# A change to a kernel

A Trainium2 kernel in raw Bass. Each change is traced through the code before it is run; then its result is given, and at the end why.

## The inputs

From the reference program:

~~~python
D_MODEL = 1024
BATCH = 1
SEQ = 1024
DEPTH = 1
N_HEADS = 8
HEAD_DIM = 64
V_HEAD_DIM = 2 * HEAD_DIM
ATTN_QK_WIDTH = 2 * N_HEADS * HEAD_DIM
ATTN_V_WIDTH = N_HEADS * V_HEAD_DIM
Q_BLOCK = 128
POOL_WINDOWS = (2, 4, 8, 16)
POOL_GROUPS = len(POOL_WINDOWS)
POOL_GROUP_DIM = 128
POOL_WIDTH = POOL_GROUPS * POOL_GROUP_DIM
N_BRANCHES = 2
IN_WIDTH = 2 * ATTN_QK_WIDTH + ATTN_V_WIDTH + POOL_WIDTH + N_BRANCHES * D_MODEL
PEER_HEADS = 8
PEER_KEYS = 128
PEER_EXPERTS = PEER_KEYS * PEER_KEYS
PEER_QUERY_DIM = 256
PEER_HALF = PEER_QUERY_DIM // 2
PEER_TOPK = 16
PEER_CHUNK = 128
DN_ALPHA = (2.0 * DEPTH) ** 0.25
DN_BETA = (8.0 * DEPTH) ** -0.25
LN_EPS = 1e-5
kernel_name = "hybrid_diffattn_pool_peer_deepnorm"
_drawn_inputs = setup_inputs
def setup_inputs(seed: int = 0) -> dict:
    key = jax.random.key(seed)
    ks = jax.random.split(key, 22)
    n = lambda k, shape, s: jax.random.normal(k, shape, jnp.float32) * s
    L, D = DEPTH, D_MODEL
    return {
        "x": n(ks[0], (BATCH, SEQ, D), 1.0),
        "w_in": n(ks[1], (L, D, IN_WIDTH), D ** -0.5),
        "b_gate": n(ks[2], (L, N_BRANCHES * D), 0.01),
        "lambda_q1": n(ks[3], (L, HEAD_DIM), 0.1),
        "lambda_k1": n(ks[4], (L, HEAD_DIM), 0.1),
        "lambda_q2": n(ks[5], (L, HEAD_DIM), 0.1),
        "lambda_k2": n(ks[6], (L, HEAD_DIM), 0.1),
        "subln_g": 1.0 + n(ks[7], (L, V_HEAD_DIM), 0.02),
        "w_attn_proj": n(ks[8], (L, ATTN_V_WIDTH, D), ATTN_V_WIDTH ** -0.5 * DN_BETA),
        "pool_w": n(ks[9], (L, POOL_GROUPS, POOL_GROUP_DIM, POOL_GROUP_DIM), POOL_GROUP_DIM ** -0.5),
        "pool_scale": 1.0 + n(ks[10], (L, POOL_WIDTH), 0.02),
        "w_pool_proj": n(ks[11], (L, POOL_WIDTH, D), POOL_WIDTH ** -0.5 * DN_BETA),
        "w_out": n(ks[12], (L, D, D), D ** -0.5 * DN_BETA),
        "ln1_g": 1.0 + n(ks[13], (L, D), 0.02),
        "ln1_b": n(ks[14], (L, D), 0.01),
        "peer_wq": n(ks[15], (L, D, PEER_HEADS * PEER_QUERY_DIM), D ** -0.5),
        "peer_subkeys": n(ks[16], (L, PEER_HEADS, 2, PEER_KEYS, PEER_HALF), PEER_HALF ** -0.5),
        "peer_u": n(ks[17], (L, PEER_EXPERTS, D), D ** -0.5),
        "peer_v": n(ks[18], (L, PEER_EXPERTS, D), DN_BETA),
        "ln2_g": 1.0 + n(ks[19], (L, D), 0.02),
        "ln2_b": n(ks[20], (L, D), 0.01),
    }
def setup_inputs(seed=0):
    import zlib
    import numpy as np
    out = dict(_drawn_inputs(seed))
    spreads = {}
    factors = {'b_gate': 7.396,
     'lambda_q1': 3.446,
     'lambda_k1': 2.922,
     'lambda_q2': 33.45,
     'subln_g': 4.057,
     'pool_scale': 3.931,
     'ln2_g': 8.029,
     'ln2_b': 16.718}
    for name, (base, spread) in spreads.items():
        noise = np.random.default_rng([zlib.crc32(name.encode()), seed]).standard_normal(out[name].shape)
        drawn = base * np.exp(spread * noise) if base else spread * noise
        out[name] = __import__('jax').numpy.asarray(drawn.astype(out[name].dtype))
    for name, factor in factors.items():
        out[name] = (out[name] * factor).astype(out[name].dtype)
    return out
~~~

## The kernel

This version passes the check below. Parts that the changes do not touch are left out, as marked.

~~~python
import itertools
from contextlib import ExitStack
import numpy as np
import concourse.bass as bass
from concourse import mybir
F32 = mybir.dt.float32
F32R = mybir.dt.float32r
I32 = mybir.dt.int32
U32 = mybir.dt.uint32
ACT = mybir.ActivationFunctionType
ALU = mybir.AluOpType
AX = mybir.AxisListType
P = 128
T = 1024
D = 1024
TT = T // P
DC = D // P
HALF = 512
H = 8
DH = 64
DV = 128
# ... lines 22 to 24 left out
NK = 128
TOPK = 16
# ... lines 27 to 30 left out
MASK = -1.0e30
# ... lines 32 to 38 left out
DIAGS = 4
NEG = -3.0e38
LEAD = 2
PE_AHEAD = 2
STEPS_AT = [2 if j < 5 else 1 if j < 13 else 0 for j in range(TOPK)]
NG = 2
GT = TT // NG
W = T // NG
PAD = 16
CA, CP = H, PG
# ... lines 49 to 56 stand in the diff
BASES = (-4000, 57)
LAND = 12
STEP = 6
NSTEP = H * GT
T_U = LAND
T_A = T_U + 4 * (NP + 3) + 2
T_B, BRANCH_LEN = T_A + 205, 9
# ... lines 64 to 67 left out
DO_EXP = (3, 5)
DO_MIX = (5, 6)
DO_TURN = (8, 7)
DO_VALUES = (11, 11)
DO_OSB = (12, 12)
DO_SQUARE = (13, 13)
# ... lines 74 to 85 stand in the diff
    return BASES[g] + T_B + BRANCH_LEN * n
def norm_at(g, n):
    return BASES[g] + T_N + NORM_LEN * n
def score_at(g, h):
    return SCORES_AT[g] + HEAD_LEN[g] * h
def stored_at(g, h):
# ... lines 92 to 100 left out
def merged(*streams):
    heads = [[next(stream, None), stream] for stream in streams]
    while True:
        live = [head for head in heads if head[0] is not None]
        if not live:
            return
        head = min(live, key=lambda item: item[0])
        yield head[0]
        head[0] = next(head[1], None)
# ... lines 110 to 119 left out
def by_vector(t):
    if not 24 <= t % SLOTS < SLOTS - 4 or t % 2 == 0:
        return False
    return step_at(1, 0) <= t < branch_at(1, 0) or (branch_at(1, 0) <= t < score_at(1, 0) and t % 4 == 1)
PE_SUMS = list(itertools.accumulate(0 if by_vector(t) else 1 for t in range(SLOTS * TT)))
DVE_SUMS = list(itertools.accumulate(1 if by_vector(t) else 0 for t in range(SLOTS * TT)))
BASED = [n for n in range(TT) if any(by_vector(t) for t in range(SLOTS * n, SLOTS * (n + 1)))]
# ... lines 127 to 131 left out
def build(nc, ctx, a, ident, k_scr, v_scr, b_scr, g_scr, y_scr, s_scr, out):
    at = Place(nc)
    x_s = [at("xh", 0, [P, DC, W], F32R), at("xl", 16, [P, DC, W], F32R)]
    w = [[at(f"wb{r}{s}", 64 + 8 * r + 4 * s, [P, DC, P], F32R) for s in range(2)] for r in range(2)]
    pooled = [[at(f"pooled{r}{s}", 48 + 4 * r + 2 * s, [P, W], F32R) for s in range(2)] for r in range(2)]
    pw_s = [at(f"pw{s}", 56 + 2 * s, [P, PG, P], F32R) for s in range(2)]
    pm_s = [at(f"pm{s}", 88 + 8 * s, [P, PG, W], F32R) for s in range(2)]
# ... lines 139 to 146 stand in the diff
    lam_t = at("lam_t", 144, [P, 2, DH])
    x_raw = [at("x_raw0", 16, [P, DC, W]), at("x_raw1", 0, [P, DC, W])]
    w_raw = [[at(f"w_raw0{k}", 105 + 4 * k, [P, DC, P]) for k in range(4)],
             [at(f"w_raw1{k}", 16 + 4 * k, [P, DC, P]) for k in range(3)]]
    q = [[at(f"q{g}{u}", (121, 28)[g] + 2 * u, [P, W]) for u in range(2)] for g in range(NG)]
    k_own = [[at(f"k{g}{u}", (125, 32)[g] + 2 * u, [P, W]) for u in range(2)] for g in range(NG)]
# ... lines 153 to 155 left out
    vT = [at(f"vT{g}", (133, 48)[g], [P, W]) for g in range(NG)]
    bias = [at(f"bias{g}", (135, 54)[g], [P, T]) for g in range(NG)]
    e = [[at(f"e0{u}", 139 + 4 * u, [P, 2, HALF]) for u in range(2)], [at("e1", 58, [P, 2, T])] * 2]
    p_a = [[at(f"a0{u}", 147 + 2 * u, [P, HALF]) for u in range(2)], [at("a1", 66, [P, T])] * 2]
# ... lines 160 to 162 left out
    o_all = [at("o0", 155, [P, H, W]), at("o1", 74, [P, H, W])]
    junk0 = at("junk0", 171, [P, DV])
    pad = [[at(f"pad{g}{i}", (80, 58)[g] + 2.25 * i, [P, PAD + W]) for i in range(3)] for g in range(NG)]
# ... lines 166 to 170 left out
    wo_1 = [at(f"wo_raw1{c}", 4 * c if c < 4 else 54 + 4 * (c - 4), [P, D]) for c in range(DC)]
    xs = [at(f"xs{g}", (48, 48)[g], [P, D]) for g in range(NG)]
    zn = [at(f"zn{g}", (52, 70)[g], [P, D]) for g in range(NG)]
    gb1 = [at(f"gb1{g}", (56, 90)[g], [P, 2, D]) for g in range(NG)]
    yT = [at(f"yT{g}", (32, 74)[g], [P, DC, W]) for g in range(NG)]
    wq = [[at(f"wq{g}{r}", (0, 40)[g] + 4 * r, [P, D]) for r in range(2)] for g in range(NG)]
# ... lines 177 to 182 left out
    ms, mhalf_a, neglam, o_gain, le, lexp, c2 = (st_a[:, 12:13], st_a[:, 13:14], st_a[:, 14:15], st_a[:, 15:16],
                                                 st_a[:, 16:18], st_a[:, 18:20], st_a[:, 20:21])
    tail = at("tail", 104.25, [P, PG, PAD])
    bg = at("bg", 104.5, [P, 2 * DC])
    psc = at("psc", 104.5625, [P, PG])
    count = at("count", 104.625, [P, PAD])
    icount = at("icount", 104.6875, [P, PAD], I32)
    st1 = at("st_c", 104.75, [P, 20])
    stats1, mv1, rstd1, nmr1, var1, mhalf1 = (st1[:, 0:12], st1[:, 12:14], st1[:, 14:15], st1[:, 15:16], st1[:, 16:17],
                                              st1[:, 17:18])
    ring = [at(f"ring{r}", 105 + 8 * r, [P, 2 * D]) for r in range(RING)]
# ... lines 194 to 205 left out
    ytok = [at(f"ytok{u}", 181 + 4 * u, [P, D]) for u in range(2)]
    z = at("z_e", 189, [P, D])
    yn = at("yn_e", 193, [P, D])
    gb = at("gb_e", 197, [P, 2, D])
# ... lines 210 to 216 left out
    i16 = at("i16", 205.8125, [P, TOPK])
    i16_raw = at("i16_raw", 205.875, [P, TOPK], I32)
    esum = at("esum", 206, [P, RH])
    st = at("st_e", 206.125, [P, 20])
    stats, mv, rstd, nmr, var, mhalf = (st[:, 0:12], st[:, 12:14], st[:, 14:15], st[:, 15:16], st[:, 16:17],
                                        st[:, 17:18])
    ps = [ctx.enter_context(nc.psum_tensor(f"w_ps{i}", [P, HALF], F32)) for i in range(4)]
    o_ps = [[ctx.enter_context(nc.psum_tensor(f"r_o{u}{half}", [P, HALF], F32)) for half in range(2)] for u in range(2)]
    def unit_bank(g, i):
        return ps[i % 2] if g == 0 else ps[0]
    def score_bank(g, wh):
        return o_ps[0][wh] if g == 0 else ps[1 + wh]
    def turn_bank(g, k):
        return ps[2 + k % 2] if g == 0 else ps[3]
    def value_bank(g):
        return o_ps[1][0] if g == 0 else ps[3]
    def out_bank(g):
        return o_ps[1][1] if g == 0 else ps[2]
    def sem(name):
        return ctx.enter_context(nc.semaphore("r_" + name))
    consts, lam_loaded, lam_exp, lam_step, bias_made, bias_in, small_in, pw_in = (
        sem("consts"), sem("lam_loaded"), sem("lam_exp"), sem("lam_step"), sem("bias_made"), sem("bias_in"),
        sem("small_in"), sem("pw_in"))
    x_in, x_hi, x_split = [sem(f"x_in{c}") for c in range(DC)], sem("x_hi"), sem("x_split")
    w_in, w_hi, w_split, unit, evac = ([sem(f"w_in{k}") for k in range(4)], sem("w_hi"), sem("w_split"), sem("unit"),
                                       sem("evac"))
    v_turned, v_copied, k_saved, v_saved, k_back, v_back = (
        sem("v_turned"), sem("v_copied"), [sem("k_saved0"), sem("k_saved1")], [sem("v_saved0"), sem("v_saved1")],
# ... lines 245 to 256 left out
    o_hi, o_split = sem("o_hi"), sem("o_split")
    c_in, c_hi, c_split, c_unit, gated, merge_done = ([sem("c_in0"), sem("c_in1")], sem("c_hi"), sem("c_split"),
                                                      sem("c_unit"), sem("gated"), sem("merge_done"))
    wo_in, wo_hi, wo_split, gb1_in = [sem(f"wo_in{c}") for c in range(DC)], sem("wo_hi"), sem("wo_split"), sem("gb1_in")
# ... lines 261 to 268 left out
    table = sem("table")
# ... lines 270 to 280 left out
    LAST_SLOT = SLOTS * TT
    def mt_of(n):
        return mt[n % 2]
    def w_count(g, i):
        return 16 * (i // 4 + 1) if g == 0 else 16 * (UNITS // 4 + i // 3 + 1)
    @block.sync
    def _(sp):
# ... lines 288 to 294 stand in the diff
                    else:
                        sp.wait_ge(unit, UNITS * g + i - n + 1)
                kind, j = SEQ[i]
                sp.dma_start(w_raw[g][i % n][:], a["w_in"][FIRST_OF[kind] + j]).then_inc(w_in[i % n], 16)
        def gate_stores():
            for j in range(NGATE):
                yield unit_at(1, UNIT_OF["g", j]) + 4
                sp.wait_ge(evac, UNITS + UNIT_OF["g", j] + 1)
                sp.dma_start(g_scr[j], gate_out[j % 2][:]).then_inc(gate_saved[j % 2], 16)
        def keys_out():
            for h in range(H):
                yield unit_at(0, UNIT_OF["v", h]) + 6
# ... lines 307 to 310 left out
        def keys_back():
            for h in range(H):
                yield step_at(1, GT * h - 3) if h > 1 else BASES[1]
# ... lines 314 to 321 left out
        def load_branch(g, n):
            c = DC * g + n
            if n >= 2 and g == 0:
                sp.wait_ge(c_split, c - 1)
            elif n >= 2:
                sp.wait_ge(c_unit, 2 * c - 2)
            sp.dma_start(wc_raw[g][c % 2][:], a["w_branch"][n]).then_inc(c_in[c % 2], 16)
        def load_out(g):
            for c in range(DC):
                sp.dma_start(wo_0[:, c] if g == 0 else wo_1[c][:],
# ... lines 332 to 337 left out
        def rest(g):
            yield BASES[g]
            if g:
                for r in range(2):
                    sp.wait_ge(s_stored[r], 16 * g * RH // 2)
                sp.wait_ge(y1_out, 16 * GT * g)
            for c in range(DC):
                sp.dma_start(x_raw[g][:, c],
# ... lines 346 to 358 stand in the diff
                load_branch(1, 0)
            yield step_at(g, NSTEP - 1) + DO_VALUES[g] + 2
            sp.wait_ge(o_done, NSTEP * (g + 1))
            sp.wait_ge(unit, UNITS * (g + 1))
            if g:
                for r in range(2):
                    sp.wait_ge(gate_saved[r], 16 * NGATE // 2)
# ... lines 366 to 374 stand in the diff
                load_branch(g, n)
            yield branch_at(g, DC) + 1
            sp.wait_ge(merge_done, DC * (g + 1))
            for row, name in enumerate(("ln1_g", "ln1_b")):
                sp.dma_start(gb1[g][:, row], a[name].to_broadcast([P, D])).then_inc(gb1_in, 16)
            def store_y(t):
# ... lines 381 to 444 left out
        for slot in range(LAST_SLOT):
            n, k = slot // SLOTS, slot // TOPK
            advance(slot)
            if slot % TOPK == 6 and k + 3 < RH * TT:
                search_in(k + 3)
            if slot % SLOTS == 20 and n + 1 < TT:
                tokens_in(n + 1)
            if slot % SLOTS == 60 and n:
                store(n - 1)
        store(TT - 1)
# ... lines 455 to 483 stand in the diff
                yield step_at(g, k) + DO_ROOT[g]
                pool.wait_ge(ssq_ready, m + 1)
                nc.gpsimd.tensor_scalar(ms, ssq, 1.0 / DV, EPS, ALU.mult, ALU.add).then_inc(root_step, 1)
                pool.wait_ge(root_step, m + 1)
                nc.gpsimd.tensor_tensor(rstd_a, ms, mhalf_a, ALU.pow).then_inc(rstd_a_ready, 1)
        def rest(g):
            if g == 0:
                for n in range(DC):
                    yield branch_at(g, 0) - 4 + 2 * n if n < 2 else branch_at(g, n - 1) + 8
                    pool.wait_ge(c_hi, n + 1)
                    nc.gpsimd.tensor_tensor(wc[n % 2][1][:], wc_raw[g][n % 2][:], wc[n % 2][0][:].bitcast(F32),
                                            ALU.subtract).then_inc(c_split, 1)
            for n in range(GT):
# ... lines 497 to 499 left out
                nc.gpsimd.tensor_tensor(rstd1, var1, mhalf1, ALU.pow).then_inc(rstd1_ready, 1)
# ... lines 501 to 504 left out
        def root(n):
            pool.wait_ge(stat_step, 4 * n + 4)
            nc.gpsimd.tensor_tensor(rstd, var, mhalf, ALU.pow).then_inc(rstd_ready, 1)
        advance = woven(stage_chain(stage))
        advance(-1)
        for n in range(TT):
# ... lines 511 to 525 left out
        root(TT - 1)
    @block.scalar
    def _(act):
        def high(i):
            act.wait_ge(w_in[i % 4], w_count(0, i))
            if i >= 2:
                act.wait_ge(unit, i - 1)
            nc.scalar.activation(w[i % 2][0][:], w_raw[0][i % 4][:], ACT.Copy).then_inc(w_hi, 1)
        def evacuate(g, i):
            kind, j = SEQ[i]
            bank = unit_bank(g, i)
            if kind == "p":
                if j:
                    act.wait_ge(p_done, NP * g + j)
                nc.scalar.activation(pad[g][0][:, PAD:], bank[:], ACT.Copy).then_inc(evac, 1)
            elif kind == "q":
                if j >= 2:
                    act.wait_ge(s_ready, score_no(g, GT * (j - 2) + GT - 1, g, 1) + 1)
                nc.scalar.activation(q[g][j % 2][:], bank[:], ACT.Copy).then_inc(evac, 1)
            elif kind == "k":
                if j >= 2 and g == 0:
                    act.wait_ge(k_saved[j % 2], 16 * (j // 2))
                nc.scalar.activation(k_own[g][j % 2][:], bank[:], ACT.Copy).then_inc(evac, 1)
            elif kind == "v":
                if j:
                    act.wait_ge(v_turned, H * g + j)
                nc.scalar.activation(vT[g][:], bank[:], ACT.Copy).then_inc(evac, 1)
            elif g == 0:
                nc.scalar.activation(gates[0][:, j], bank[:], ACT.Tanh, bias=bg[:, j:j + 1], scale=0.5).then_inc(evac, 1)
            else:
                if j >= 2:
                    act.wait_ge(gate_saved[j % 2], 16 * (j // 2))
                nc.scalar.activation(gate_out[j % 2][:], bank[:], ACT.Tanh, bias=bg[:, j:j + 1], scale=0.5).then_inc(evac, 1)
        def values_in(g, i):
            h = SEQ[i][1]
            act.wait_ge(v_turned, H * g + h + 1)
# ... lines 562 to 564 left out
                    act.wait_ge(v_saved[h % 2], 16 * (h // 2))
            nc.scalar.activation(v_own[g][h % 2][:], unit_bank(g, i)[:].rearrange("p (t d) -> p t d", t=GT),
                                 ACT.Copy).then_inc(v_copied, 1)
        def units(g):
            if g == 0:
                for c in range(DC):
# ... lines 571 to 578 stand in the diff
            for i in range(UNITS):
                yield unit_at(g, i) + 3
                act.wait_ge(unit, UNITS * g + i + 1)
                evacuate(g, i)
                if g == 0 and i + 2 < UNITS:
                    high(i + 2)
                if SEQ[i][0] == "v":
                    yield unit_at(g, i) + 5
                    values_in(g, i)
        def pooling(g):
            for i in range(NP):
                b = NP * g + i
                if g:
                    yield unit_at(1, i) + 8
                    act.wait_ge(pm_unit, b + 1)
                    nc.scalar.activation(pm_1[:, i], ps[2 + b % 2][:], ACT.Copy,
                                         scale=psc[:, i:i + 1]).then_inc(pm_scaled, 1)
                    continue
                if i >= 2:
                    yield unit_at(0, i - 1) + 6
                    scale_pool(i - 2)
                yield unit_at(0, i) + 7
# ... lines 601 to 603 left out
                nc.scalar.activation(pooled[i % 2][0][:], pad[0][final_pad(i)][:, PAD:],
                                     ACT.Copy).then_inc(pooled_hi, 1)
            if g == 0:
                for i in range(NP - 2, NP):
                    yield unit_at(0, i) + 11
                    scale_pool(i)
        def scale_pool(j):
            act.wait_ge(pm_unit, j + 1)
            nc.scalar.activation(pm_raw[:, j], ps[2 + j % 2][:], ACT.Copy,
                                 scale=psc[:, j:j + 1]).then_inc(pm_scaled, 1)
            act.wait_ge(pm_scaled, j + 1)
            nc.scalar.activation(pm_s[0][:, j], pm_raw[:, j], ACT.Copy).then_inc(pm_hi, 1)
        def exponents(g):
            for k in range(NSTEP):
                m = NSTEP * g + k
                n = g * HALF + keys_of(g, k, g)
                yield step_at(g, k) + DO_EXP[g]
                act.wait_ge(mx_ready, m + 1)
                for wh in range(2):
                    nc.scalar.activation(e[g][k % 2][:, wh, 0:n], e[g][k % 2][:, wh, 0:n], ACT.Exp,
                                         bias=nmx[:, wh:wh + 1], accum_out=den[:, wh:wh + 1]).then_inc(e_ready, 1)
        def turned_out(g):
            for k in range(NSTEP):
                m = NSTEP * g + k
                for c in range(g + 1):
                    n = keys_of(g, k, c)
                    yield step_at(g, k) + DO_TURN[g] + 1 + 2 * c
# ... lines 631 to 635 left out
                    nc.scalar.activation(aT[g][c if g else k % 2][:, 0:n], turn_bank(g, k)[:, 0:n],
                                         ACT.Copy).then_inc(aT_copied, 1)
        def head_norm(g):
            for k in range(NSTEP):
                m = NSTEP * g + k
                yield step_at(g, k) + DO_SQUARE[g]
                act.wait_ge(o_copied, m + 1)
                if g == 0:
                    spare = junk0[:]
# ... lines 645 to 652 stand in the diff
                if m:
                    act.wait_ge(on_turned, m)
                nc.scalar.activation(on[:], osb[:], ACT.Copy, scale=rstd_a).then_inc(on_ready, 1)
        def rest(g):
            def branch_high(n):
                act.wait_ge(c_in[n % 2], 16 * (n // 2 + 1))
                if n >= 2:
                    act.wait_ge(c_unit, 2 * n - 2)
                nc.scalar.activation(wc[n % 2][0][:], wc_raw[0][n % 2][:], ACT.Copy).then_inc(c_hi, 1)
            if g == 0:
                for c in range(H):
                    yield step_at(0, GT * c + GT - 1) + DO_OT[0] + 1 if c == H - 1 else step_at(0, NSTEP - 1) + c
                    if c == 0:
                        act.wait_ge(unit, UNITS)
                    act.wait_ge(o_ready, GT * (c + 1))
# ... lines 668 to 682 stand in the diff
                elif n >= 2:
                    act.wait_ge(mixed, 2 * n - 2)
                nc.scalar.activation(mt_of(n)[0][:], gates[0][:, 0:DC, n * P:(n + 1) * P], ACT.Copy).then_inc(m_hi, 1)
            def turned(n):
                for half in range(2):
                    act.wait_ge(tr_ready, 2 * (GT * g + n) + half + 1)
                    nc.scalar.activation(yT[g][:, 4 * half:4 * half + 4, n * P:(n + 1) * P],
                                         ps[2 + half][:].rearrange("p (c t) -> p c t", c=4),
                                         ACT.Copy).then_inc(tr_copied, 1)
# ... lines 692 to 694 left out
            for n in range(GT):
# ... lines 696 to 704 left out
                nc.scalar.activation(zn[g][:], zn[g][:], ACT.Identity, scale=rstd1, bias=nmr1).then_inc(zn_ready, 1)
            yield norm_at(g, GT) + 14
            turned(GT - 1)
            def scores_out(hp):
# ... lines 709 to 712 left out
                nc.scalar.activation(s_out[g][k % 2][:, :, p * NK:(p + 1) * NK],
                                     ps[2 + hp % 2][:].rearrange("p (t n) -> p t n", t=GT),
                                     ACT.Copy).then_inc(s_copied, 1)
            half = HEAD_LEN[g] // 2
            for h in range(RH):
                k = RH * g + h
                for p in range(2):
# ... lines 720 to 724 left out
                    nc.scalar.activation(qT[g][hp % 2][:], ps[hp % 2][:], ACT.Copy).then_inc(q_copied, 1)
# ... lines 726 to 737 left out
        def normalize(n):
# ... lines 739 to 741 left out
            nc.scalar.activation(yn[:], z[:], ACT.Identity, scale=rstd, bias=nmr).then_inc(yn_ready, 1)
        def coefficients(n, slot):
# ... lines 744 to 750 left out
            for j in range(GROUP):
                e_ = slot % TOPK + j
                nc.scalar.activation(coef[:, slot + j:slot + j + 1], gel[:, slot + j:slot + j + 1], ACT.Copy,
# ... lines 754 to 787 left out
    def _(dve):
        spread_i = i16[:].unsqueeze(1).to_broadcast([P, TOPK, TOPK])
        PER = 17
        def setup():
            dve.wait_ge(lam_loaded, 16 * 5)
            for i in range(2):
                nc.vector.tensor_tensor_reduce(lam_t[:, i, :], lam_in[:, 2 * i, :], lam_in[:, 2 * i + 1, :], 1.0, 0.0,
                                               ALU.mult, ALU.add, le[:, i:i + 1]).then_inc(lam_step, 1)
            nc.vector.tensor_scalar(o_gain, o_gain, 1.0 - LAM_INIT, None, ALU.mult).then_inc(lam_step, 1)
        def setup_2():
            dve.wait_ge(bias_made, 1)
            nc.vector.tensor_scalar(bias[0][:], bias[0][:], 1.0 / SCALE, None, ALU.mult).then_inc(bias_made, 1)
            dve.wait_ge(consts, 8)
            nc.vector.tensor_copy(count[:], icount[:]).then_inc(consts, 1)
            dve.wait_ge(consts, 9)
            nc.vector.reciprocal(count[:], count[:]).then_inc(consts, 1)
            dve.wait_ge(lam_exp, 1)
            nc.vector.tensor_tensor(neglam, lexp[:, 1:2], lexp[:, 0:1], ALU.subtract).then_inc(lam_step, 1)
# ... lines 806 to 810 left out
            dve.wait_ge(consts, 10)
        def pooling(g):
            if g == 0:
                for c in range(DC):
                    yield BASES[0] + c + 0.5
                    dve.wait_ge(x_hi, c + 1)
                    nc.vector.tensor_tensor(x_s[1][:, c], x_raw[0][:, c], x_s[0][:, c].bitcast(F32),
                                            ALU.subtract).then_inc(x_split, 1)
                dve.wait_ge(pw_hi, 1)
                nc.vector.tensor_tensor(pw_s[1][:], pw_raw[0][:], pw_s[0][:].bitcast(F32),
                                        ALU.subtract).then_inc(pw_split, 1)
                setup_2()
            base = pad[g][0]
            for i, window in enumerate(WINDOWS):
# ... lines 825 to 827 left out
                def then(ins):
                    ins.then_inc(p_step, 1)
# ... lines 830 to 866 left out
                nc.vector.scalar_tensor_tensor(pad[g][dst][:, begin:], pad[g][src][:, begin:], 1.0 / window,
                                               base[:, begin:], ALU.mult, ALU.subtract).then_inc(p_done, 1)
                if g == 0:
                    yield unit_at(g, i) + 8
                    dve.wait_ge(pooled_hi, b + 1)
                    nc.vector.tensor_tensor(pooled[b % 2][1][:], pad[g][dst][:, PAD:], pooled[b % 2][0][:].bitcast(F32),
                                            ALU.subtract).then_inc(pooled_split, 1)
            if g == 0:
                for j in range(NP):
                    yield max(unit_at(0, j) + 11, unit_at(0, NP - 1) + 9)
                    dve.wait_ge(pm_hi, j + 1)
                    nc.vector.tensor_tensor(pm_s[1][:, j], pm_raw[:, j], pm_s[0][:, j].bitcast(F32),
                                            ALU.subtract).then_inc(pm_split, 1)
        def logits(g):
            for k in range(NSTEP):
# ... lines 882 to 884 left out
                for c in range(g + 1):
                    n = keys_of(g, k, c)
                    for wh in range(2):
                        i = score_no(g, k, c, wh)
                        yield step_at(g, k) + DO_LOGIT[g] + (2 * c + wh if g else 0)
                        if c == wh == 0:
                            if k == 0 and g == 0:
                                dve.wait_ge(bias_in, 16)
                            elif k == 0:
                                dve.wait_ge(bias_in, 32)
                            if k % GT == 0:
                                if m:
                                    dve.wait_ge(logit_done, i)
                                nc.vector.tensor_scalar(bias[g][:], bias[g][:], 0.5, None,
                                                        ALU.mult).then_inc(bias_step, 1)
                                dve.wait_ge(bias_step, H * g + h + 1)
# ... lines 901 to 903 left out
                        begin = c * HALF + (TT - 1 - qt) * P
                        nc.vector.tensor_tensor_reduce(e[g][k % 2][:, wh, c * HALF:c * HALF + n],
                                                       score_bank(g, wh)[:, 0:n], bias[g][:, begin:begin + n], SCALE,
# ... lines 907 to 911 left out
                yield step_at(g, k) + DO_MIX[g]
# ... lines 913 to 927 left out
        def outputs(g):
            for k in range(NSTEP):
                m = NSTEP * g + k
                yield step_at(g, k) + DO_OSB[g]
# ... lines 932 to 935 left out
        def transposed(g):
            for k in range(NSTEP):
                m = NSTEP * g + k
                yield step_at(g, k) + DO_OT[g] + 1
# ... lines 940 to 942 left out
        def rest(g):
            if g == 0:
                for c in range(H):
                    yield (step_at(0, GT * c + GT - 1) + DO_OT[0] + 2 if c == H - 1
                           else step_at(0, NSTEP - 1) + c + 0.5)
                    dve.wait_ge(o_hi, c + 1)
                    nc.vector.tensor_tensor(o_s[1][:, c], o_all[0][:, c], o_s[0][:, c].bitcast(F32),
                                            ALU.subtract).then_inc(o_split, 1)
# ... lines 951 to 956 stand in the diff
                dve.wait_ge(c_unit, 2 * c + 1)
                dve.wait_ge(evac, UNITS * (g + 1))
                nc.vector.scalar_tensor_tensor(gates[g][:, n], gates[g][:, n], 1.0, ps[2 * (c % 2)][:], ALU.add,
                                               ALU.mult).then_inc(gated, 1)
                yield branch_at(g, n + 1)
                dve.wait_ge(c_unit, 2 * c + 2)
                nc.vector.scalar_tensor_tensor(gates[g][:, n + DC], gates[g][:, n + DC], 1.0, ps[2 * (c % 2) + 1][:],
                                               ALU.add, ALU.mult).then_inc(gated, 1)
                yield branch_at(g, n + 1) + 1
# ... lines 966 to 977 stand in the diff
                nc.vector.tensor_tensor(lo[:], gates[0][:, 0:DC, n * P:(n + 1) * P], hi[:].bitcast(F32),
                                        ALU.subtract).then_inc(m_split, 1)
            yield norm_at(g, 0)
            if g == 0:
                low_m(0)
            dve.wait_ge(gb1_in, 32 * (g + 1))
            for n in range(GT):
# ... lines 985 to 988 left out
                for half in range(2):
                    cols = slice(half * HALF, (half + 1) * HALF)
# ... lines 991 to 996 left out
                    nc.vector.scalar_tensor_tensor(zn[g][:, cols], xs[g][:, cols], 2.0 * ALPHA, ps[half][:], ALU.mult,
# ... lines 998 to 1019 left out
        def retrieve(g):
# ... lines 1021 to 1023 left out
            def seal(ins):
                ins.then_inc(step, 1)
                return next(steps)
            dve.wait_ge(s_in[g % SBUFS], 16 * (g // SBUFS + 1))
            for p in range(2):
                ins = nc.vector.max(top[:, p, 0:8], rows[:, p])
            done = seal(ins)
            yield
            dve.wait_ge(step, done)
            for p in range(2):
                nc.vector.max_index(topi[:, p, 0:8], top[:, p, 0:8], rows[:, p])
                ins = nc.vector.match_replace(s2[:, p], top[:, p, 0:8], rows[:, p], NEG)
            done = seal(ins)
# ... lines 1037 to 1039 left out
            for p in range(2):
                ins = nc.vector.max(top[:, p, 8:16], s2[:, p])
            done = seal(ins)
            yield
            dve.wait_ge(step, done)
            for p in range(2):
                ins = nc.vector.max_index(topi[:, p, 8:16], top[:, p, 8:16], s2[:, p])
            done = seal(ins)
# ... lines 1048 to 1092 left out
            nc.vector.tensor_scalar(gate[:, h, :], best[:, h, :], best[:, h, 0:1], None,
                                    ALU.subtract).then_inc(exp_in, 1)
# ... lines 1095 to 1104 left out
        def join(n, half):
# ... lines 1106 to 1108 left out
            cols = slice(half * HALF, (half + 1) * HALF)
            if n in BASED:
                dve.wait_ge(vsummed, DVE_SUMS[SLOTS * (n + 1) - 1])
                nc.vector.tensor_tensor(z[:, cols], z[:, cols], o_ps[n % 2][half][:], ALU.add).then_inc(joined, 1)
# ... lines 1113 to 1169 left out
        dve.wait_ge(table, 3)
# ... lines 1171 to 1203 left out
    def _(pe):
        def triple(out, lhs, rhs, first, last):
            for i, (l, r) in enumerate(((0, 0), (0, 1), (1, 0))):
                ins = nc.tensor.matmul(out, lhs[l], rhs[r], start=first and i == 0, stop=last and i == 2)
            return ins
        def units(g):
            for i in range(UNITS):
# ... lines 1211 to 1220 left out
                if i >= behind:
                    pe.wait_ge(evac, u - behind + 1)
                    kind, j = SEQ[i - behind]
                    if kind == "v":
                        pe.wait_ge(v_copied, H * g + j + 1)
                for c in range(DC):
                    yield unit_at(g, i) + c // 3
                    if g == 0:
                        if i == 0:
                            pe.wait_ge(x_split, c + 1)
                        ins = triple(bank[:], [t[:, c, :] for t in w[i % 2]], [t[:, c, :] for t in x_s], c == 0,
                                     c == DC - 1)
                    else:
                        if i == 0:
                            pe.wait_ge(x_in[c], 32)
                        ins = nc.tensor.matmul(bank[:], w_raw[1][i % 3][:, c, :], x_raw[1][:, c, :], start=c == 0,
                                               stop=c == DC - 1)
                ins.then_inc(unit, 1)
                if SEQ[i][0] == "v":
                    yield unit_at(g, i) + 4
                    pe.wait_ge(evac, u + 1)
                    if i == NP + 2 and g == 0:
                        pe.wait_ge(consts, 5)
                    for b in range(GT):
                        ins = nc.tensor.transpose(bank[:, b * P:(b + 1) * P], vT[g][:, b * P:(b + 1) * P], ident[:])
                    ins.then_inc(v_turned, 1)
# ... lines 1247 to 1265 left out
        def scores(g):
            for k in range(NSTEP):
                h = k // GT
                qs = slice(k % GT * P, (k % GT + 1) * P)
                for c in range(g + 1):
                    yield step_at(g, k) + 2 * c
                    if c == 0 and k % GT == 0:
                        pe.wait_ge(evac, UNITS * g + UNIT_OF["k", h] + 1)
                        if k == 0:
                            pe.wait_ge(pm_scaled, NP * (g + 1))
# ... lines 1276 to 1288 left out
        def turns(g):
            for k in range(NSTEP):
                m = NSTEP * g + k
                for c in range(g + 1):
# ... lines 1293 to 1302 left out
                    for b in range(keys_of(g, k, c) // P):
                        begin = c * HALF + b * P
                        ins = nc.tensor.transpose(turn_bank(g, k)[:, b * P:(b + 1) * P], p_a[g][k % 2][:, begin:begin + P],
                                                  ident[:])
                    ins.then_inc(a_turned, 1)
        def values(g):
            for k in range(NSTEP):
# ... lines 1310 to 1313 left out
                pe.wait_ge(v_copied, H * g + h + 1)
# ... lines 1315 to 1318 left out
                for c in range(g + 1):
                    source = v_own[g][h % 2] if c == g else v_old[h % 2]
                    blocks = keys_of(g, k, c) // P
                    for b in range(blocks):
                        ins = nc.tensor.matmul(value_bank(g)[:, 0:DV], aT[g][c if g else k % 2][:, b * P:(b + 1) * P],
                                               source[:, b, :], start=c + b == 0, stop=c == g and b == blocks - 1)
                ins.then_inc(o_done, 1)
        def outs(g):
            for k in range(NSTEP):
                m = NSTEP * g + k
                yield step_at(g, k) + DO_OT[g]
# ... lines 1330 to 1335 left out
                nc.tensor.transpose(out_bank(g)[:, 0:P], on[:], ident[:]).then_inc(on_turned, 1)
        def rest(g):
            yield branch_at(g, 0)
            pe.wait_ge(evac, UNITS * (g + 1))
            for n in range(DC):
                c = DC * g + n
                yield branch_at(g, n)
# ... lines 1343 to 1348 left out
                bank = ps[2 * (c % 2)]
                for j in range(CA):
                    yield branch_at(g, n) + j * BRANCH_LEN // (CA + CP)
                    if g == 0:
                        if n == 0:
                            pe.wait_ge(o_split, j + 1)
                        ins = triple(bank[:], [t[:, j, :] for t in wc[c % 2]], [t[:, j, :] for t in o_s], j == 0,
                                     j == CA - 1)
                    else:
                        if n == 0:
                            pe.wait_ge(o_ready, NSTEP + GT * (j + 1))
                        ins = nc.tensor.matmul(bank[:], wc_raw[1][c % 2][:, j, :], o_all[1][:, j, :], start=j == 0,
                                               stop=j == CA - 1)
                ins.then_inc(c_unit, 1)
                bank = ps[2 * (c % 2) + 1]
                for j in range(CP):
                    yield branch_at(g, n) + (CA + j) * BRANCH_LEN // (CA + CP)
                    if g == 0:
                        if n == 0:
                            pe.wait_ge(pm_split, j + 1)
                        ins = triple(bank[:], [t[:, CA + j, :] for t in wc[c % 2]], [t[:, j, :] for t in pm_s], j == 0,
                                     j == CP - 1)
                    else:
                        ins = nc.tensor.matmul(bank[:], wc_raw[1][c % 2][:, CA + j, :], pm_1[:, j, :], start=j == 0,
                                               stop=j == CP - 1)
                ins.then_inc(c_unit, 1)
            def turn(n):
                t = GT * g + n
                pe.wait_ge(y1_ready, t + 1)
                for half in range(2):
                    if n:
                        pe.wait_ge(tr_copied, 2 * (t - 1) + half + 1)
                    for b in range(4):
                        c = 4 * half + b
                        ins = nc.tensor.transpose(ps[2 + half][:, b * P:(b + 1) * P], zn[g][:, c * P:(c + 1) * P], ident[:])
                    ins.then_inc(tr_ready, 1)
            for n in range(GT):
# ... lines 1386 to 1392 left out
                for half in range(2):
                    if n:
                        pe.wait_ge(z1_ready, 2 * (t - 1) + half + 1)
                    cols = slice(half * HALF, (half + 1) * HALF)
                    for c in range(DC):
                        yield norm_at(g, n) + (8 * half + c) * NORM_LEN // 16
# ... lines 1399 to 1405 stand in the diff
                                pe.wait_ge(wo_in[c], 32)
                            ins = nc.tensor.matmul(ps[half][:], gates[1][:, c, n * P:(n + 1) * P], wo_1[c][:, cols],
                                                   start=c == 0, stop=c == DC - 1)
                    ins.then_inc(mixed, 1)
                if n:
                    yield norm_at(g, n + 1)
# ... lines 1412 to 1414 left out
            def compare(hp):
# ... lines 1416 to 1418 left out
                for j in range(GT):
                    ins = nc.tensor.matmul(ps[2 + hp % 2][:, j * NK:(j + 1) * NK], qT[g][hp % 2][:, j * P:(j + 1) * P],
                                           kT[g][:, hp % HP, :], start=True, stop=True)
                ins.then_inc(scored, 1)
            part = HEAD_LEN[g] // 2
            for h in range(RH):
                k = RH * g + h
                for p in range(2):
# ... lines 1427 to 1434 left out
                    for c in range(DC):
                        yield score_at(g, h) + part * p + c * part // DC
                        ins = nc.tensor.matmul(ps[hp % 2][:], wq[g][hp % 2][:, c * P:(c + 1) * P], yT[g][:, c, :],
                                               start=c == 0, stop=c == DC - 1)
                    ins.then_inc(q_unit, 1)
# ... lines 1440 to 1445 left out
        def spread(n, slot):
# ... lines 1447 to 1451 left out
            for half in range(2):
                ins = nc.tensor.matmul(o_ps[n % 2][half][:], diag[(u - 1) % DIAGS][:],
                                       ring[t % RING][:, D + half * HALF:D + (half + 1) * HALF],
                                       start=slot == 0, stop=slot == SLOTS - 1)
            ins.then_inc(summed, 1)
        advance = woven(stage_chain(stage))
        advance(-1)
        for n in range(TT):
# ... lines 1460 to 1463 left out
def program(nc, a, out):
    at = Place(nc)
    k_scr = nc.dram_tensor("k_scr", (H, P, W), F32).ap()
    v_scr = nc.dram_tensor("v_scr", (H, P, GT, DV), F32).ap()
    b_scr = nc.dram_tensor("b_scr", (P, T), F32).ap()
    g_scr = nc.dram_tensor("g_scr", (NGATE, P, W), F32).ap()
    y_scr = nc.dram_tensor("y_scr", (TT, P, D), F32).ap()
    s_scr = nc.dram_tensor("s_scr", (NG, RH, P, GT, 2 * NK), F32).ap()
    ident = at("ident", 207.25, [P, P])
    with ExitStack() as ctx:
        build(nc, ctx, a, ident, k_scr, v_scr, b_scr, g_scr, y_scr, s_scr,
# ... lines 1475 to 1501 left out
~~~

## The check

Each version is built for the chip and then run in the instruction-level simulator with its race detector on. The run must end, and the outputs must be finite and agree with the reference within bounds. A version can fail by a data race, a semaphore race, a deadlock, NaN or inf, wrong values, a read of memory that it has not written, or a refusal by the build. The simulator fills memory that was never written with NaN and refuses most reads of bytes that still belong to an earlier tile. The race detector takes semaphore waits and drains, with what follows from them, as order. Queue order serves between TensorE's matmuls and transposes, except in the row-tile case below; on another engine it does not order a compute instruction's write after an earlier compute instruction's read, whatever the distance. It also counts as data races, when nothing orders them, two engines on one PSUM bank and 32-partition quadrant, reads included; two matmuls from different row tiles of one tiling mode into one bank and quadrant; and two Pool instructions in which different Q7 cores both read or both write the same 16 partitions, the cores being counted from each operand's start partition. A wait on an engine's compute instruction covers its earlier compute instructions. Most reads of SBUF or PSUM bytes last written under another tensor's name are refused, padding included.

## Change 1, to the kernel above

~~~diff
--- before.py
+++ after.py
@@ -49,8 +49,10 @@
 NP, NGATE = PG, 2 * DC
 SBUFS = 4
 SEQ = [("p", i) for i in range(NP)] + [(r, 0) for r in "qkv"]
+GATES_AT = (1, 2, 1, 2, 1, 2, 2, 5)
 for _h in range(H):
-    SEQ += ([(r, _h + 1) for r in "qkv"] if _h + 1 < H else []) + [("g", 2 * _h), ("g", 2 * _h + 1)]
+    SEQ += [(r, _h + 1) for r in "qkv"] if _h + 1 < H else []
+    SEQ += [("g", sum(GATES_AT[:_h]) + j) for j in range(GATES_AT[_h])]
 UNITS = len(SEQ)
 UNIT_OF = {use: i for i, use in enumerate(SEQ)}
 FIRST_OF = {"q": 0, "k": H, "v": 2 * H, "p": 3 * H, "g": 3 * H + NP}
@@ -74,12 +76,12 @@
 DO_ROOT = (15, 15)
 DO_ON = (17, 17)
 DO_OT = (22, 22)
+UNIT_T = [T_U + 4 * i for i in range(NP + 3)]
+for _h in range(H):
+    UNIT_T += [T_A + GT * STEP * _h + t for t in ((1, 6, 11, 16, 21) if _h == H - 1 else
+                                                  (0, 4, 8, 16) if GATES_AT[_h] == 1 else (0, 4, 8, 14, 18))]
 def unit_at(g, i):
-    if i < NP + 3:
-        return BASES[g] + T_U + 4 * i
-    i -= NP + 3
-    head, j = (i // 5, i % 5) if i < 5 * (H - 1) else (H - 1, i - 5 * (H - 1) + 5)
-    return BASES[g] + T_A + GT * STEP * head + (0, 4, 8, 14, 18, 2, 6)[j]
+    return BASES[g] + UNIT_T[i]
 def step_at(g, k):
     return BASES[g] + T_A + STEP * k
 def branch_at(g, n):
@@ -139,8 +141,9 @@
     pm_raw = at("pm_raw", 96, [P, PG, W])
     o_s = [at("oh", 0, [P, H, W], F32R), at("ol", 16, [P, H, W], F32R)]
     wc = [[at(f"wc{r}{s}", 64 + 12 * r + 6 * s, [P, CA + CP, P], F32R) for s in range(2)] for r in range(2)]
-    wo_s = [at("wo0", 0, [P, DC, D], F32R), at("wo1", 64, [P, DC, D], F32R)]
-    mt = [[at(f"mt{u}{s}", (96, 105)[u] + 4 * s, [P, DC, P], F32R) for s in range(2)] for u in range(2)]
+    wo_high = [at(f"wo_high{c}", 105 + 4 * c if c < 2 else 137 + 4 * c, [P, D], F32R) for c in range(DC)]
+    wo_low = at("wo_low", 113, [P, DC, D], F32R)
+    mt = [[at(f"mt{u}{s}", (96, 173)[u] + 4 * s, [P, DC, P], F32R) for s in range(2)] for u in range(2)]
     wo_0 = at("wo_raw0", 113, [P, DC, D])
     iota = at("iota", 139, [P, T], I32)
     lam_in = at("lam_in", 143, [P, 4, DH])
@@ -288,7 +291,7 @@
         def units(g):
             n = raw_uses(g)
             for i in range(UNITS):
-                yield BASES[g] + (0.5 if i else 0) if i < n else unit_at(g, i - n) + 3 if g else unit_at(g, max(i - n - 1, 0)) + 1
+                yield BASES[g] + (1 if i else -1) if i < n else unit_at(g, i - n) + 3 if g else unit_at(g, max(i - n - 1, 0)) + 1
                 if i >= n:
                     if g == 0:
                         sp.wait_ge(w_split, i - n + 1)
@@ -346,13 +349,14 @@
                              a["xT"][c * P:(c + 1) * P, g * W:(g + 1) * W]).then_inc(x_in[c], 16)
             sp.dma_start(pw_raw[g][:], a["pool_w"]).then_inc(pw_in, 16)
             if g == 0:
+                yield unit_at(0, 2)
+                sp.wait_ge(bias_made, 2)
+                sp.dma_start(b_scr, bias[0][:]).then_inc(bias_in, 16)
+                yield step_at(0, 0)
                 for c in range(2):
                     load_branch(0, c)
                 sp.dma_start(gb[:, 0], a["ln2_g"].to_broadcast([P, D])).then_inc(gb_in, 16)
                 sp.dma_start(gb[:, 1], a["ln2_b"].to_broadcast([P, D])).then_inc(gb_in, 16)
-                yield unit_at(0, 2)
-                sp.wait_ge(bias_made, 2)
-                sp.dma_start(b_scr, bias[0][:]).then_inc(bias_in, 16)
             else:
                 sp.wait_ge(bias_in, 16)
                 sp.dma_start(bias[1][:], b_scr).then_inc(bias_in, 16)
@@ -366,9 +370,9 @@
                 for half in range(2):
                     sp.dma_start(gates[1][:, DC * half:DC * (half + 1)],
                                  g_scr[DC * half:DC * (half + 1)].rearrange("j p w -> p j w")).then_inc(gate_back, 16)
-                load_branch(1, 1)
                 yield step_at(g, NSTEP - 1) + DO_ON[g] + 2
                 sp.wait_ge(on_ready, NSTEP * (g + 1))
+                load_branch(1, 1)
             load_out(g)
             for n in range(2, DC):
                 yield branch_at(g, n - 1)
@@ -455,29 +459,32 @@
         sp.wait_ge(stored, 16 * TT)
     @block.gpsimd
     def _(pool):
-        nc.gpsimd.memset(ident[:], 0.0).then_inc(consts, 1)
-        nc.gpsimd.iota(iota[:], [[1, T]], base=-(TT - 1) * P, channel_multiplier=-1).then_inc(consts, 1)
-        nc.gpsimd.memset(mhalf_a, -0.5).then_inc(consts, 1)
-        pool.wait_ge(consts, 3)
-        nc.gpsimd.affine_select(out=ident[:], in_=ident[:], compare_op=ALU.not_equal, fill=1.0, base=0,
-                                pattern=[[-1, P]], channel_multiplier=1).then_inc(consts, 1)
-        nc.gpsimd.tensor_copy(bias[0][:], iota[:]).then_inc(consts, 1)
-        pool.wait_ge(consts, 5)
-        nc.gpsimd.affine_select(out=bias[0][:], in_=bias[0][:], compare_op=ALU.is_ge, fill=MASK, base=(TT - 1) * P,
-                                pattern=[[-1, T]], channel_multiplier=1).then_inc(bias_made, 1)
-        nc.gpsimd.iota(icount[:], [[1, PAD]], base=1, channel_multiplier=0).then_inc(consts, 1)
-        nc.gpsimd.memset(mhalf1, -0.5).then_inc(consts, 1)
-        nc.gpsimd.memset(pad[0][0][:, 0:PAD], 0.0).then_inc(consts, 1)
-        nc.gpsimd.iota(i16_raw[:], [[1, TOPK]], base=0, channel_multiplier=0).then_inc(table, 1)
-        nc.gpsimd.memset(mhalf, -0.5).then_inc(table, 1)
-        pool.wait_ge(table, 2)
-        nc.gpsimd.tensor_copy(i16[:], i16_raw[:]).then_inc(table, 1)
+        def setup():
+            nc.gpsimd.memset(ident[:], 0.0).then_inc(consts, 1)
+            nc.gpsimd.iota(iota[:], [[1, T]], base=-(TT - 1) * P, channel_multiplier=-1).then_inc(consts, 1)
+            nc.gpsimd.memset(mhalf_a, -0.5).then_inc(consts, 1)
+            pool.wait_ge(consts, 3)
+            nc.gpsimd.affine_select(out=ident[:], in_=ident[:], compare_op=ALU.not_equal, fill=1.0, base=0,
+                                    pattern=[[-1, P]], channel_multiplier=1).then_inc(consts, 1)
+            nc.gpsimd.tensor_copy(bias[0][:], iota[:]).then_inc(consts, 1)
+            pool.wait_ge(consts, 5)
+            nc.gpsimd.affine_select(out=bias[0][:], in_=bias[0][:], compare_op=ALU.is_ge, fill=MASK, base=(TT - 1) * P,
+                                    pattern=[[-1, T]], channel_multiplier=1).then_inc(bias_made, 1)
+            nc.gpsimd.iota(icount[:], [[1, PAD]], base=1, channel_multiplier=0).then_inc(consts, 1)
+            nc.gpsimd.memset(mhalf1, -0.5).then_inc(consts, 1)
+            nc.gpsimd.memset(pad[0][0][:, 0:PAD], 0.0).then_inc(consts, 1)
+            nc.gpsimd.iota(i16_raw[:], [[1, TOPK]], base=0, channel_multiplier=0).then_inc(table, 1)
+            nc.gpsimd.memset(mhalf, -0.5).then_inc(table, 1)
+            pool.wait_ge(table, 2)
+            nc.gpsimd.tensor_copy(i16[:], i16_raw[:]).then_inc(table, 1)
         def units(g):
             for i in range(UNITS):
                 yield unit_at(g, 0) - 3 + i if i < 2 else unit_at(g, i - 2) + 4
                 pool.wait_ge(w_hi, i + 1)
                 nc.gpsimd.tensor_tensor(w[i % 2][1][:], w_raw[g][i % 4][:], w[i % 2][0][:].bitcast(F32),
                                         ALU.subtract).then_inc(w_split, 1)
+                if i == 1:
+                    setup()
         def roots(g):
             for k in range(NSTEP):
                 m = NSTEP * g + k
@@ -571,8 +578,9 @@
                     yield BASES[0] + c
                     act.wait_ge(x_in[c], 16)
                     nc.scalar.activation(x_s[0][:, c], x_raw[0][:, c], ACT.Copy).then_inc(x_hi, 1)
-                    if c < 2:
-                        high(c)
+                    if c == 0:
+                        high(0)
+                high(1)
                 act.wait_ge(pw_in, 16)
                 nc.scalar.activation(pw_s[0][:], pw_raw[0][:], ACT.Copy).then_inc(pw_hi, 1)
                 act.wait_ge(bg_halved, 1)
@@ -645,8 +653,8 @@
                 elif k < NSTEP - GT:
                     spare = o_all[1][:, H - 1, 0:P]
                 else:
-                    act.wait_ge(unit, 2 * UNITS)
-                    spare = x_raw[1][:, 0, 0:P]
+                    act.wait_ge(v_turned, 2 * H)
+                    spare = vT[1][:, 0:P]
                 nc.scalar.activation(spare, osb[:], ACT.Square, accum_out=ssq).then_inc(ssq_ready, 1)
                 yield step_at(g, k) + DO_ON[g]
                 act.wait_ge(rstd_a_ready, m + 1)
@@ -668,15 +676,16 @@
                     nc.scalar.activation(o_s[0][:, c], o_all[0][:, c], ACT.Copy).then_inc(o_hi, 1)
                     if c < 2:
                         branch_high(c)
-                for n in range(2, DC):
-                    yield branch_at(0, n - 1) + 7
-                    branch_high(n)
                 for c in range(DC):
-                    yield branch_at(0, DC) + 1
+                    if c:
+                        yield branch_at(0, c) + 7
+                        if c + 1 < DC:
+                            branch_high(c + 1)
+                    yield branch_at(0, c) + 8
+                    if c == 0:
+                        act.wait_ge(o_split, H)
                     act.wait_ge(wo_in[c], 16)
-                    if c == 0:
-                        act.wait_ge(c_unit, 2 * DC)
-                    nc.scalar.activation(wo_s[0][:, c], wo_0[:, c], ACT.Copy).then_inc(wo_hi, 1)
+                    nc.scalar.activation(wo_high[c][:], wo_0[:, c], ACT.Copy).then_inc(wo_hi, 1)
             def high_m(n):
                 if n == 0:
                     act.wait_ge(merge_done, DC)
@@ -951,6 +960,10 @@
             else:
                 yield branch_at(1, 0) + 8
                 dve.wait_ge(gate_back, 32)
+            def low_out(c):
+                dve.wait_ge(wo_hi, c + 1)
+                nc.vector.tensor_tensor(wo_low[:, c], wo_0[:, c], wo_high[c][:].bitcast(F32),
+                                        ALU.subtract).then_inc(wo_split, 1)
             for n in range(DC):
                 c = DC * g + n
                 yield branch_at(g, n) + 7
@@ -966,12 +979,8 @@
                 dve.wait_ge(gated, 2 * c + 2)
                 nc.vector.tensor_tensor(gates[g][:, n], gates[g][:, n], gates[g][:, n + DC],
                                         ALU.add).then_inc(merge_done, 1)
-            if g == 0:
-                for c in range(DC):
-                    yield branch_at(0, DC) + 1.5
-                    dve.wait_ge(wo_hi, c + 1)
-                    nc.vector.tensor_tensor(wo_s[1][:, c], wo_0[:, c], wo_s[0][:, c].bitcast(F32),
-                                            ALU.subtract).then_inc(wo_split, 1)
+                if g == 0:
+                    low_out(n)
             def low_m(n):
                 hi, lo = mt_of(n)
                 dve.wait_ge(m_hi, n + 1)
@@ -1399,7 +1408,7 @@
                         if g == 0:
                             if n + half == 0:
                                 pe.wait_ge(wo_split, c + 1)
-                            ins = triple(ps[half][:], [t_[:, c, :] for t_ in mt_of(n)], [t_[:, c, cols] for t_ in wo_s],
+                            ins = triple(ps[half][:], [t_[:, c, :] for t_ in mt_of(n)], [wo_high[c][:, cols], wo_low[:, c, cols]],
                                          c == 0, c == DC - 1)
                         else:
                             if n + half == 0:
~~~

### Trace

1. The diff, hunk by hunk.
 - `GATES_AT` alters how many gate units each head gets in `SEQ`; `UNIT_OF` follows.
 - `UNIT_T` replaces the arithmetic in `unit_at`.
 - `wo_s` becomes `wo_high[c]` (105, 109, then 145 to 165) and `wo_low` (113); `mt[1]` moves from 105 to 173.
 - SP: the first raw weight load moves to `BASES[g] - 1`, the others to `+ 1`.
 - SP: the two `load_branch(0, c)` and the `gb` loads move behind the `b_scr` store.
 - SP: `load_branch(1, 1)` moves behind the wait on `on_ready`.
 - Pool: the constants move into `setup()`, called after the second `w_split`.
 - ACT: `high(1)` moves after all `x_hi`.
 - ACT: the junk output of the last Squares moves from `x_raw[1]` to `vT[1]`.
 - ACT and DVE: the `wo` splits move into the branch phase; PE reads the new operands.

2. Counts. `GATES_AT` sums to 1+2+1+2+1+2+2+5 = 16 = `NGATE`. `SEQ` has 7 + 21 + 16 = 44 entries; the old form had 7 + 7·5 + 2 = 44. `UNIT_T` has 7, then 4,5,4,5,4,5,5 for heads 0 to 6, then 5: 7+32+5 = 44. `w_count` needs 44 divisible by 4, which holds. In heads 0 to 6, q, k and v stay at offsets 0, 4, 8, as before. Only gates move.

3. Do the later gates upset a consumer? The last gate unit is at `T_A`+168+21 = +189, evacuated at +192. PE's `rest` waits `evac` >= 44 per group from `T_A`+205. In group 1 the last `gate_stores` entry is at +193, and SP's wait for `gate_saved` comes at +186+11+2 = +199, so every store is on the queue by then. `gate_out[j % 2]` is guarded by `gate_saved[j % 2]` at 16·(j//2): for j = 2 it is 16, for j = 15 it is 112. PE's bank reuse goes by index with `evac`. No gate now comes earlier than before, except within the last head's relative order, so bytes that gates inherit are freer. Closed.

4. Is the space of `wo_high` free when written? A `[P, D]` fp32 tile takes 4 KiB. Tiles 0 and 1 cover 105 to 113, the old `w_raw0` slots 0 and 1. ACT has done `act.wait_ge(unit, UNITS)` at c = 0; each unit needed `w_split`, so Pool's reads are finished. Tiles 2 to 7 cover 145 to 169: among others part of `e0` (to 147), `a0` (147 to 151), and `o_all[0]` (155 to 171). ACT waits `o_split` >= 8 first. The eighth `o_split` follows all DVE reads of `o_all[0]`, the ACT reads through `o_hi`, and the last head output, which itself follows `o_done` 32 and so every turn and mix. Closed by `act.wait_ge(o_split, H)`.

5. `wo_low` lies exactly on `wo_0`, 113 to 145. Does the in-place subtraction destroy unread data? `low_out(c)` waits `wo_hi` >= c+1, so ACT has read chunk c; DVE then reads `wo_0[:, c]` and writes `wo_low[:, c]` at the same elements, equal layout, two inputs, a mode without split halves. Chunk c = 7 does not touch chunk 6. PE reads `wo_low[:, c]` after `wo_split` >= c+1, under the name just written, and `wo_high[c]` is covered through `wo_hi`. The operand order high, low matches `triple`'s (0,0), (0,1), (1,0) with `mt_of(n)`.

6. The removed `act.wait_ge(c_unit, 2 * DC)` protected bytes 0 to 32 and 64 to 96, which `wo_s` no longer uses. `mt[0]` at 96 stays behind `merge_done` >= 8, which implies all `gated` and all `c_unit`. `mt[1]` at 173 to 181 is also written after that. The tenants of 173 in group 0 are in left-out lines; were it the raw branch weights, `c_unit` 16 implies `c_split` 8. Later ring gathers depend on group 0's scores, hence on all `mixed`.

7. Could the interleaving deadlock? ACT trip c = 0: `wo_high[0]`. c = 1: `branch_high(2)` waits `c_unit` 2, then `wo_high[1]`. c = 6: `branch_high(7)` waits `c_unit` 12. c = 7: no branch, `wo_high[7]`. DVE's `low_out(n)` waits `wo_hi` n+1, which needs at most `c_unit` 2n plus DMA. DVE has by then gated branch n, so PE's c_unit 2n is already in. `load_out(0)` is issued before branches 2 to 7. No cycle.

8. Pool `setup()` after two splits. `w_hi` 2 comes from `high(1)`, which ACT issues before `pw_hi` and before its wait on `bg_halved`. DVE's `setup_2` waits `bias_made` 1, then available. SP waits `bias_made` 2 at `unit_at(0, 2)`, after the x, pw and first four weight loads. The chain ACT, Pool, DVE, ACT runs forward. `consts` still counts 1 to 8 on Pool and 9, 10 on DVE. PE's `consts` >= 5 precedes the first transpose. `mhalf_a` and `pad[0][0]`'s head are read later, the latter behind `consts` 10.

9. The new junk in `vT[1][:, 0:P]`, bytes 48 to 48.5. `v_turned` >= 16 means PE has read the last `vT[1]`; the v7 evacuation is at +144+8+3 = +155, before the Square of k = 28 at +181. SP's `load_branch(1, 1)`, `load_out(1)` and later `xs[1]` at 48 all follow `on_ready` 64, which covers the Squares. The position of `gates[1]`, loaded before that wait, is left out.

10. SP's first `w_raw[1]` load is now at 56, ahead of `rest(1)` at 57 with its waits on `s_stored` and `y1_out`. It writes 16 to 20 KiB. Was it unguarded before? At 57 it tied with `rest(1)`, and `min` takes the earlier stream of a list that is left out. What group 0 tenant lies last at 16 to 20 is left out as well. Group 0's score stores are presumably issued by SP after their copies. No printed line shows an overlap. This stays an open place.

11. Forecast: counts, aliases and wait chains that are printed all close. The riskiest new access is the `wo_high[c]` write over `o_all[0]`, closed by `act.wait_ge(o_split, H)`. The residual risk is a race from the load at 56 or from a hidden tenant of 173. A pass is expected.

Verdict before the run: it passes the check (chance of passing: 77 in 100).

### Result

The version passed the check. It also gave the right result on a Trainium2 chip.

## Why change 1 passed

A near version deadlocked:

~~~text
DeadlockException: Deadlock detected!
simulate(): machine quiescent with 22 timeline(s) still parked — deadlock:
  Core 0: ACT waits for PE, PE waits for ACT.
  Core 0: ACT is stuck at I-8309 (Activation, kernel.py:658): r_unit (Sem124) is 86 and must be >= 88. PE I-25191 (Matmult, kernel.py:1248) would add 1, but comes 23 instructions after I-25162, where PE is stuck; 1 more i
~~~

From that version to this one:

~~~diff
--- before.py
+++ after.py
@@ -371,7 +371,7 @@
                     sp.dma_start(gates[1][:, DC * half:DC * (half + 1)],
                                  g_scr[DC * half:DC * (half + 1)].rearrange("j p w -> p j w")).then_inc(gate_back, 16)
-                load_branch(1, 1)
                 yield step_at(g, NSTEP - 1) + DO_ON[g] + 2
                 sp.wait_ge(on_ready, NSTEP * (g + 1))
+                load_branch(1, 1)
             load_out(g)
             for n in range(2, DC):
@@ -654,6 +654,6 @@
                     spare = o_all[1][:, H - 1, 0:P]
                 else:
-                    act.wait_ge(unit, 2 * UNITS)
-                    spare = x_raw[1][:, 0, 0:P]
+                    act.wait_ge(v_turned, 2 * H)
+                    spare = vT[1][:, 0:P]
                 nc.scalar.activation(spare, osb[:], ACT.Square, accum_out=ssq).then_inc(ssq_ready, 1)
                 yield step_at(g, k) + DO_ON[g]
@@ -677,12 +677,12 @@
                     if c < 2:
                         branch_high(c)
-                for n in range(2, DC + 2):
-                    if n < DC:
-                        yield branch_at(0, n - 1) + 7
-                        branch_high(n)
-                    if n == 2:
+                for c in range(DC):
+                    if c:
+                        yield branch_at(0, c) + 7
+                        if c + 1 < DC:
+                            branch_high(c + 1)
+                    yield branch_at(0, c) + 8
+                    if c == 0:
                         act.wait_ge(o_split, H)
-                    yield branch_at(0, n - 1) + 8
-                    c = n - 2
                     act.wait_ge(wo_in[c], 16)
                     nc.scalar.activation(wo_high[c][:], wo_0[:, c], ACT.Copy).then_inc(wo_hi, 1)
@@ -980,9 +980,6 @@
                 nc.vector.tensor_tensor(gates[g][:, n], gates[g][:, n], gates[g][:, n + DC],
                                         ALU.add).then_inc(merge_done, 1)
-                if g == 0 and n:
-                    low_out(n - 1)
-            if g == 0:
-                yield branch_at(0, DC) + 2
-                low_out(DC - 1)
+                if g == 0:
+                    low_out(n)
             def low_m(n):
                 hi, lo = mt_of(n)
~~~

The place that could most easily have broken is the Square of steps 28 to 31 in group 1. ACT runs its queue in order, so any wait there must not depend on a later ACT instruction. Step 28's Square stands at T_A+168+13 = T_A+181.

The change moves the last head's units to 169, 174, 179, 184 and 189 past T_A. Unit 41 is therefore evacuated at 182, after that Square. Group 1 has one unit bank, `ps[0]`, so unit 42's matmuls need that evacuation.

The near version kept `act.wait_ge(unit, 2 * UNITS)`, that is 88. Its message shows `r_unit` at 86, with units 0 to 41 of group 1 done and ACT parked in front of unit 41's evacuation. The message does not name PE's wait. It may be the one for `evac` before unit 42, or one for an ACT copy such as step 29's first `aT_copied` at 182, which also stands behind the Square. Either way unit 42 needs unit 41's evacuation, so 88 cannot be reached.

This version waits for `v_turned` 16 and writes `vT[1]`. The last v unit is at 152, evacuated at 155 and turned at 156, all ahead of 181, and PE's turn is the last use of `vT[1]` as head data. In the starting kernel the last units stood at 170 and 174, evacuated by 177, which made the wait for 88 safe.

The deciding rule comes from the code: an in-order queue cannot wait for work that needs its own later instructions.

The trace in hindsight. The forecast was right, but the deciding risk was only grazed. Step 9 put v7's evacuation at +155 before the Square at +181, which is why the new wait can be met. It never tied the removed wait for 88 to the gates moved past +181, and step 7 looked for cycles only in the `wo` splits.

Step 3 is false in "except within the last head's relative order": g11 to g15 all come later too, for example g15 at +189 instead of +174.

The simulator pass leaves no reported race from the load at 56 or from `mt[1]` at 173, the doubts of steps 10 and 6. Step 4's `w_split` chain, step 6's tenant, step 9's `gates[1]` and step 10's store order rested on left-out lines.

To carry over. When a change moves units later on a static schedule, recheck each wait on their total count: on an in-order queue, no increment that the wait needs may depend on an instruction queued behind it.
